# A change to a kernel

A Trainium2 kernel in raw Bass. Each change is traced through the code before it is run; then its result is given, and at the end why.

## The inputs

From the reference program:

~~~python
D_MODEL = 1024
BATCH = 1
SEQ = 2048
DEPTH = 2
N_A_LAYERS = DEPTH // 2
N_B_LAYERS = DEPTH - N_A_LAYERS
CONV_WIDTH = 3
N_HEADS = 8
HEAD_DIM = 64
ATT_WIDTH = N_HEADS * HEAD_DIM
Q_BLOCK = 128
RMS_EPS = 1e-6
DEPTH_2 = 1
D_MIX = 1024
POOL_WINDOWS = (2, 4, 8, 16)
POOL_WIDTH = 512
POOL_GROUP = POOL_WIDTH // len(POOL_WINDOWS)
N_KV_HEADS = 2
ATTN_WIDTH = N_HEADS * HEAD_DIM
KV_WIDTH = N_KV_HEADS * HEAD_DIM
N_IDX_HEADS = 8
IDX_DIM = 64
TOPK_MAX = 256
ROPE_THETA = 10000.0
EPS = 1e-6
SPLITS = (POOL_WIDTH, POOL_WIDTH, ATTN_WIDTH, KV_WIDTH, KV_WIDTH, ATTN_WIDTH,
          N_IDX_HEADS * IDX_DIM, IDX_DIM, N_IDX_HEADS)
D_IN_PROJ = 2888
_drawn_inputs = setup_inputs
def setup_inputs(seed=0):
    out = dict(first_inputs(seed))
    for name, value in second_inputs(seed + 1).items():
        if name != "x":
            out[name + "_2"] = value
    return out
def setup_inputs(seed=0):
    import zlib
    import numpy as np
    out = dict(_drawn_inputs(seed))
    spreads = {}
    factors = {'norm_kv': 6.591, 'norm_b': 6.823, 'b_ada_2': 5.373, 'q_norm_w_2': 8.0, 'k_norm_w_2': 8.0}
    for name, (base, spread) in spreads.items():
        noise = np.random.default_rng([zlib.crc32(name.encode()), seed]).standard_normal(out[name].shape)
        drawn = base * np.exp(spread * noise) if base else spread * noise
        out[name] = __import__('jax').numpy.asarray(drawn.astype(out[name].dtype))
    for name, factor in factors.items():
        out[name] = (out[name] * factor).astype(out[name].dtype)
    return out
~~~

## The kernel

This version passes the check below. Parts that the changes do not touch are left out, as marked.

~~~python
import math
import concourse.bass as bass
import numpy as np
from concourse import mybir
from collections import namedtuple
from contextlib import ExitStack, contextmanager
F32 = mybir.dt.float32
F32R = mybir.dt.float32r
ALU = mybir.AluOpType
ACT = mybir.ActivationFunctionType
P = 128
SEQ, DM = 2048, 1024
TILES = SEQ // P
KC = DM // P
NT = SEQ // 512
# ... lines 16 to 19 left out
    def sb(self, name, shape, dt=F32):
        return self.ctx.enter_context(self.nc.sbuf_tensor("s_" + name, shape, dt, side=self.side))
    def ps(self, name, shape, dt=F32):
# ... lines 23 to 26 left out
PART = HALF_SEQ // 2
# ... lines 28 to 46 left out
def load_pair(eng, raw, landed, w_in_a, g):
# ... lines 48 to 50 left out
    for slot, of in ((M.A11_B11, one[0]), (M.A21, two[0]), (M.A22_T4, two[1]), (M.A12_B21, one[1])):
        eng.dma_start(raw[:, slot], of).then_inc(landed, 16)
def phase_mixer(nc, sem, x, norm_a, w_in_a, conv_a, w_out_a, ident, xt_hi, xt_lo, early_raw, late_raw, x_late, y_t, y_out, space, landed, split, next_product, acc, pt, rows):
# ... lines 54 to 64 left out
    with ExitStack() as ctx:
        al = Alloc(nc, ctx)
# ... lines 67 to 84 left out
        first = al.sb("mx_first", [P, PART])
# ... lines 86 to 94 left out
        ps = [*(of[:].rearrange("p (a n) -> p a n", a=2) for of in acc), *(of[:].rearrange("p a k n -> p a (k n)") for of in pt)]
        x_in = [sem(f"nx_x_in{j}") for j in range(2)]
        norm_in, ready = sem("nx_norm_in"), sem("nx_ready")
        squared, rooted, inverted, normed = sem("nx_squared"), sem("nx_rooted"), sem("nx_inverted"), sem("nx_normed")
        transposed, taken, made = sem("nx_transposed"), sem("nx_taken"), sem("nx_made")
        early_hi, early_lo = sem("nx_early_hi"), sem("nx_early_lo")
        row_in, col_in, row_squared, row_rooted, row_inverted, row_normed = (sem("mx_row_" + of) for of in ("in", "col_in", "squared", "rooted", "inverted", "normed"))
# ... lines 102 to 104 left out
        cw_in, summed, hi_done, lo_done, product = sem("mx_cw_in"), sem("mx_summed"), sem("mx_hi_done"), sem("mx_lo_done"), sem("mx_product")
# ... lines 106 to 131 left out
        def _(sp):
# ... lines 133 to 157 left out
            def load_next(part):
                sp.wait_ge(lo_done, MULTS * (END + part))
                sp.dma_start(raw[part][:].rearrange("p (c a) k n -> p c (a k n)", a=2),
                             w_out_a.rearrange("(h c p) n -> h p c n", h=2, p=P)[part]).then_inc(w_in[part], 16)
# ... lines 162 to 209 left out
        def _(act):
            nc.scalar.preload_act_table(ACT.Sqrt)
            act.wait_ge(ready, 3)
            def square(i):
                j = i % 2
                act.wait_ge(x_in[j], 32 * (i // 2 + 1))
                for s in range(2):
# ... lines 217 to 219 left out
                    nc.scalar.activation(xn[:, j, s], xin[:, j, s], ACT.Square, accum_out=ss[:, j, s:s + 1]).then_inc(squared, 1)
                    act.wait_ge(squared, 2 * i + s + 1)
                    nc.scalar.activation(root[:, j, s:s + 1], ss[:, j, s:s + 1], ACT.Sqrt, bias=eps, scale=1.0 / DM).then_inc(rooted, 1)
# ... lines 223 to 243 left out
            def split_hi(g, m):
                if m in (M.A11_B11, M.A12_B21, M.A22_T4):
                    act.wait_ge(w_in[g % 2], 64 * (g // 2 + 1))
                else:
                    act.wait_ge(summed, 4 * g + (1, 2, 3, 4)[(M.S1_T1, M.S2_T2, M.S3_T3, M.S4_B22).index(m)])
# ... lines 249 to 263 left out
            def keep_first(g):
# ... lines 265 to 267 left out
                nc.scalar.activation(first[:], bank_of(ps, g, M.A11_B11), ACT.Copy).then_inc(first_kept, 1)
# ... lines 269 to 313 left out
        def _(dve):
            def norm(i):
                j = i % 2
                for s in range(2):
                    dve.wait_ge(rooted, 2 * i + s + 1)
# ... lines 319 to 321 left out
            def factors(w, done, before, b12):
                nc.vector.tensor_tensor(w[:, M.S1_T1], b12, w[:, M.A11_B11], ALU.subtract).then_inc(done, 1)
                nc.vector.tensor_tensor(w[:, M.S3_T3], w[:, M.S4_B22], b12, ALU.subtract).then_inc(done, 1)
                dve.wait_ge(done, before + 2)
                nc.vector.tensor_tensor(w[:, M.S2_T2], w[:, M.S4_B22], w[:, M.S1_T1], ALU.subtract).then_inc(done, 1)
                dve.wait_ge(done, before + 3)
# ... lines 328 to 353 left out
            def add_up(g, n):
# ... lines 355 to 358 left out
                if n == 1:
                    dve.wait_ge(summed, 4 * g + 1)
# ... lines 361 to 363 left out
                if n == 3:
                    dve.wait_ge(summed, 4 * g + 2)
                    ins = nc.vector.tensor_tensor(w[:, M.S4_B22], w[:, M.A12_B21], w[:, M.S2_T2], ALU.subtract)
                ins.then_inc(summed, 1)
# ... lines 368 to 379 left out
            def combine(g, m):
# ... lines 381 to 384 left out
                if m == M.S2_T2:
                    dve.wait_ge(first_kept, g + 1)
                    nc.vector.tensor_tensor(u2[:], b, first[:], ALU.add).then_inc(u2_made, 1)
# ... lines 388 to 390 left out
                if m == M.A12_B21:
                    nc.vector.tensor_tensor(upper[:, 0:PART], b, first[:], ALU.add).then_inc(c11_left, 1)
# ... lines 393 to 541 left out
    def at(name, offset, slot, shape, dt=F32):
# ... lines 543 to 545 left out
def make_factors(nc, dve, slot, done, before, b12):
# ... lines 547 to 549 left out
    dve.wait_ge(done, before + 2)
    nc.vector.tensor_tensor(slot(M.S2_T2), slot(M.S4_B22), slot(M.S1_T1), ALU.subtract).then_inc(done, 1)
    dve.wait_ge(done, before + 3)
    nc.vector.tensor_tensor(slot(M.A22_T4), slot(M.S2_T2), slot(M.A12_B21), ALU.subtract).then_inc(done, 1)
class ProjectSpace:
    MOD = 3 * DM // 2
    STEPS = 2 * KC
    AHEAD_BLOCKS = ((slice(0, 3), slice(3, KH)), (slice(0, KH),))
    def __init__(self, nc, sem, at_hi):
        KB = 1024
        S, UNIT = 8 * KB, P // 2
        hi, lo, rest = (at_hi + n * MULTS * S for n in range(3))
        block = [P, KH, PART]
        def at(name, offset, shape, dt=F32):
# ... lines 564 to 568 left out
        self.first, self.u2 = (at(of, hi + 3 * S + (4 + 2 * n) * KB, [P, PART]) for n, of in enumerate(("first", "u2")))
# ... lines 570 to 581 left out
        self.scale, self.c_col, self.ones, self.oa_small = small[:, 0:2 * KC], small[:, 2 * KC:3 * KC], small[:, 3 * KC:3 * KC + 1], small[:, 3 * KC + 1:]
        self.w_in, self.norms_in = [sem(f"pb_w_in{j}") for j in range(2)], sem("pb_norms_in")
        self.scaled, self.summed, self.w_hi_done, self.w_lo_done = sem("pb_scaled"), sem("pb_summed"), sem("pb_w_hi"), sem("pb_w_lo")
# ... lines 585 to 599 left out
    def scale_weights(self, nc, act, g, half):
        M = Strassen
        act.wait_ge(self.w_in[g % 2], 64 * (g // 2 + 1))
        act.wait_ge(self.norms_in, 32)
        first, last = ((M.A11_B11, M.A21), (M.A12_B21, M.A22_T4))[half]
# ... lines 605 to 608 left out
    def add_up(self, nc, dve, g, n):
# ... lines 610 to 614 left out
        if n == 1:
            dve.wait_ge(self.summed, 4 * g + 1)
# ... lines 617 to 619 left out
        if n == 3:
            dve.wait_ge(self.summed, 4 * g + 2)
            ins = nc.vector.tensor_tensor(w[:, M.S4_B22], w[:, M.A12_B21], w[:, M.S2_T2], ALU.subtract)
        ins.then_inc(self.summed, 1)
    def split_hi(self, nc, act, g, m):
        act.wait_ge(self.summed, 4 * (g + 1))
# ... lines 626 to 669 left out
def out_a_programs(nc, sem, x, y_t, y_stored, ident, space, landed, split, product, acc, pt, x1, h_late, proj, weights, norms, c_in, w_ada, b_ada, mod_kept):
# ... lines 671 to 681 left out
    added, squared, rooted = sem("oa_added"), sem("oa_squared"), sem("oa_rooted")
# ... lines 683 to 691 left out
    def sync(sp):
# ... lines 693 to 704 left out
        for n in range(TILES):
# ... lines 706 to 718 left out
            if n == 9:
# ... lines 720 to 723 left out
                with nc.allow_non_contiguous_dma(reason="a norm's weight, once"):
                    for which, norm in enumerate(norms):
                        sp.dma_start(proj.scale[:, which * KC:which * KC + KC], norm.rearrange("(k p) -> p k", p=P)).then_inc(proj.norms_in, 16)
# ... lines 727 to 731 left out
    def gpsimd(pool):
        nc.gpsimd.memset(eps, EPS).then_inc(ready, 1)
        nc.gpsimd.memset(proj.ones, 1.0).then_inc(proj.mod_ready, 1)
# ... lines 735 to 737 left out
    def scalar(act):
# ... lines 739 to 746 left out
        def stats(n):
# ... lines 748 to 752 left out
            nc.scalar.activation(xn[:, j], xin[:, j], ACT.Square, accum_out=ss[:, j:j + 1]).then_inc(squared, 1)
            act.wait_ge(squared, n + 1)
            nc.scalar.activation(root[:, j:j + 1], ss[:, j:j + 1], ACT.Sqrt, bias=eps, scale=1.0 / DM).then_inc(rooted, 1)
# ... lines 756 to 798 left out
    def vector(dve):
# ... lines 800 to 808 left out
        def norm(n):
            j = n % DEEP
            dve.wait_ge(rooted, n + 1)
# ... lines 812 to 880 left out
def project_programs(nc, sem, proj, acc, pt, weights, h_late, out_t, mod_kept, mod_row, next_space):
# ... lines 882 to 892 left out
    first, u2, u3, upper, lower, mod, ones, MOD = proj.first, proj.u2, proj.u3, proj.upper, proj.lower, proj.mod, proj.ones, proj.MOD
    u4 = upper[:, PART:]
    sums, turned = ([of[:].rearrange(f"{dims} -> p a ({inner})", a=2) for of in banks] for banks, dims, inner in ((acc, "p (a n)", "n"), (pt, "p a k n", "k n")))
    ps = [sums[0], turned[0], sums[1], turned[1]]
# ... lines 897 to 970 left out
    def scalar(act):
# ... lines 972 to 981 left out
        def keep_first(g):
# ... lines 983 to 985 left out
            nc.scalar.activation(first[:], bank_of(ps, g, M.A11_B11), ACT.Copy).then_inc(first_kept, 1)
# ... lines 987 to 1020 left out
    def vector(dve):
# ... lines 1022 to 1029 left out
        def combine(g, m):
# ... lines 1031 to 1034 left out
            if m == M.S2_T2:
                dve.wait_ge(first_kept, g + 1)
                nc.vector.tensor_tensor(u2[:], b, first[:], ALU.add).then_inc(u2_made, 1)
# ... lines 1038 to 1042 left out
            if m == M.A12_B21:
                nc.vector.tensor_tensor(upper[:, 0:PART], b, first[:], ALU.add).then_inc(c11_left, 1)
# ... lines 1045 to 1133 left out
class SecondOutSpace:
    AC = 4
    DEEP = 4
    EARLY = 2
    def __init__(self, nc, sem, right):
        at, KB, AC, D = nc.alloc_sbuf_tensor_at, 1024, self.AC, self.DEEP
# ... lines 1140 to 1143 left out
        base = nc.sbuf_base + 2 * KC * SEQ * 4
# ... lines 1145 to 1149 left out
        self.norms, self.norms_s = (at("s_pr_" + of, [P, 2], F32, offset=base + 44 * KB + 256 + n * 32) for n, of in enumerate(("norms", "norms_s")))
# ... lines 1151 to 1158 left out
        self.cols_in, self.norms_in, self.scale_made = sem("ob_cols_in"), sem("pr_norms_in"), sem("ob_scale_made")
# ... lines 1160 to 1183 left out
HD = 64
HEADS = 8
CHUNK = 512
class FirstHeads:
    def __init__(self, nc, sem, base):
# ... lines 1189 to 1203 left out
    def load_first(self, sp, kvqg_t, stored, product, before):
# ... lines 1205 to 1207 left out
        sp.wait_ge(product, before + M.S2_T2 + 1)
# ... lines 1209 to 1216 left out
    def split_first_high(self, nc, act, product, before):
        act.wait_ge(product, before)
# ... lines 1219 to 1230 left out
def phase_stick(nc, sem, kvqg_t, o_t, ident, loaded, space, w_out_b, x1, mod_row, norm_w, head_norms):
# ... lines 1232 to 1267 left out
    with ExitStack() as ctx:
        al = Alloc(nc, ctx)
# ... lines 1270 to 1300 left out
        def _(sp):
# ... lines 1302 to 1321 left out
            with nc.allow_non_contiguous_dma(reason="a few values of each channel, once"):
                for n, of in enumerate((mod_row[DM:2 * DM], norm_w, mod_row[0:DM])):
                    sp.dma_start(space.cols[:, n], of.rearrange("(k p) -> p k", p=P)).then_inc(space.cols_in, 16)
                for n, of in enumerate(head_norms):
                    w = of.rearrange("(p a) -> p a", a=1)
                    for at in range(0, P, 32):
                        half = at % HD
                        sp.dma_start(space.norms[at:at + 32, n:n + 1], w[half:half + 32]).then_inc(space.norms_in, 16)
                        sp.dma_start(space.norms_s[at:at + 32, n:n + 1], w[half ^ 32:(half ^ 32) + 32]).then_inc(space.norms_in, 16)
# ... lines 1331 to 1360 left out
        def _(act):
            def split(n, pair, piece):
                j, cols = pair % 2, piece_cols(piece)
                if n == 0:
                    return
                if pair >= 2:
                    act.wait_ge(z_ready, 2 * EACH * (pair - 1))
                act.wait_ge(k_in[piece], 16 * (pair + 1))
                nc.scalar.activation(k_hi[:, j, cols], k_raw[:, cols], ACT.Copy).then_inc(kh_done, 1)
                act.wait_ge(q_in[piece], 16 * (pair + 1))
                nc.scalar.activation(q_hi[:, j, cols], q_raw[:, cols], ACT.Copy).then_inc(qh_done, 1)
# ... lines 1372 to 1414 left out
        def _(dve):
            dve.wait_ge(edge_set, 1)
            def split(n, pair, piece):
                j, cols = pair % 2, piece_cols(piece)
                if n:
                    dve.wait_ge(kh_done, n + 1)
                    nc.vector.tensor_tensor(loaded.k_lo_of(pair)[:, cols], k_raw[:, cols], k_hi[:, j, cols].bitcast(F32), ALU.subtract).then_inc(kl_done, 1)
                    dve.wait_ge(qh_done, n + 1)
                    nc.vector.tensor_tensor(q_lo[:, j, cols], q_raw[:, cols], q_hi[:, j, cols].bitcast(F32), ALU.subtract).then_inc(ql_done, 1)
                dve.wait_ge(v_in[piece], 16 * (pair + 1))
                if pair:
                    dve.wait_ge(v_turned, n - PIECES + 1)
                nc.vector.tensor_tensor(v_step[:, cols], v_raw[:, j, cols], v_raw[:, j, 1 + cols.start:1 + cols.stop],
                                        ALU.subtract).then_inc(stepped, 1)
# ... lines 1429 to 1457 left out
            for t in range(-2, U + 2):
# ... lines 1459 to 1475 left out
                if t > -2:
                    for c in chores_at(t):
                        split(*c)
        @block.tensor
        def _(pe):
            def scores(u):
# ... lines 1482 to 1489 left out
                for m, (q, k) in enumerate(((q_high, k_high), (q_high, k_low), (q_low, k_high))):
                    for s in range(2):
                        rows_s = slice(s * HD, s * HD + HD)
# ... lines 1493 to 1517 left out
            def weigh(u):
# ... lines 1519 to 1524 left out
                for c in range(0, n, P):
                    for s in range(2):
                        rows_s = slice(s * HD, s * HD + HD)
# ... lines 1528 to 1540 left out
def phase_out_b(nc, sem, space, x1, o_t, kvqg_t, norm_f, ident, xf, xt_hi, xt_lo, xt_raw, next_w, next_ps):
    AC, D, EARLY = space.AC, space.DEEP, space.EARLY
    PIECE_TILES = 4
    with ExitStack() as ctx:
        al = Alloc(nc, ctx)
# ... lines 1546 to 1555 left out
        product, added, weighted, squared = sem("ob_product"), sem("ob_added"), sem("ob_weighted"), sem("ob_squared")
# ... lines 1557 to 1597 left out
        def _(act):
# ... lines 1599 to 1603 left out
            def squares(t):
# ... lines 1605 to 1608 left out
                nc.scalar.activation(junk[:], space.x_of(t), ACT.Square, accum_out=ss[:, j, 0:1]).then_inc(squared, 1)
                act.wait_ge(squared, 2 * t + 1)
                nc.scalar.activation(root[:, j, 0:1], ss[:, j, 0:1], ACT.Sqrt, bias=eps, scale=1.0 / DM).then_inc(rooted1, 1)
                act.wait_ge(weighted, t + 1)
                nc.scalar.activation(junk[:], y[:, j], ACT.Square, accum_out=ss[:, j, 1:2]).then_inc(squared, 1)
# ... lines 1614 to 1638 left out
        def _(dve):
# ... lines 1640 to 1648 left out
            def first_inverse(t):
# ... lines 1650 to 1653 left out
                dve.wait_ge(squared, 2 * t + 2)
                nc.vector.tensor_scalar(mean, ss[:, j, 1:2], r1[:, j:j + 1], 1.0 / DM, ALU.mult, ALU.mult).then_inc(averaged, 1)
            def norm(t):
# ... lines 1657 to 1669 left out
            for i in range(STEPS):
# ... lines 1671 to 1682 left out
                if 0 <= i - 1 < TILES:
                    first_inverse(i - 1)
                    norm(i - 1)
# ... lines 1686 to 1688 left out
        def _(pe):
# ... lines 1690 to 1715 left out
            for i in range(STEPS):
                if i < TILES:
                    multiply(i)
                if 0 <= i - TILES < NT - 1:
# ... lines 1720 to 1724 left out
HALO = max(WINDOWS)
# ... lines 1726 to 1728 left out
ROW_U, ROW_GP, ROW_Q, ROW_K, ROW_V, ROW_GA, ROW_QI, ROW_KI, ROW_WI = (int(r) for r in np.cumsum([0, 512, 512, 512, 128, 128, 512, 512, 64]))
# ... lines 1730 to 1734 left out
class AttentionSpace:
    def __init__(self, nc, sem):
        self.nc, self.sem = nc, sem
    def before_rotation(self, right):
        KB = 1024
        self.k_first = right.sb("sa_k_first", [P, 2, KV_HEADS, P], F32R)
        self.w_mix = self.nc.alloc_sbuf_tensor_at("s_pr_w_mix", [P, len(WINDOWS), P], F32, offset=self.nc.sbuf_top)
        self.pad = right.sb("sa_pad", [P, 32])
        self.ki_qi_q = right.sb("sa_ki_qi_q", [P, 4, SEQ], F32R)
        base = self.nc.sbuf_top
        self.ki_hi, self.ki_lo = self.ki_qi_q[:, 0], self.ki_qi_q[:, 1]
# ... lines 1746 to 1751 stand in the diff
        self.ki_in = [self.sem(f"sa_ki_in{n}") for n in range(len(KEY_PIECES["index"]))]
        self.q_in, self.qi_in = ([self.sem(f"sa_{of}_in{j}") for j in range(2)] for of in ("q", "qi"))
        self.rows_out, self.rows_stored = [self.sem(f"pr_out{j}") for j in range(2)], [0, 0]
        self.last_rows_out = self.sem("pr_last_out")
        self.wi_in, self.k_first_in = self.sem("sa_wi_in"), self.sem("sa_k_first_in")
    def before_selection(self, left):
        KB, at = 1024, self.nc.alloc_sbuf_tensor_at
# ... lines 1759 to 1762 left out
        self.out_w += [at(f"s_oc_w_arg{n}", [P, DM], F32R, offset=from_arg + (8 * n + 4) * KB) for n in range(6)]
        from_k, self.k_hi = place("sa_k_hi", [P, KV_HEADS, SEQ], F32R)
        self.k_lo = left.sb("sa_k_lo", [P, KV_HEADS, SEQ], F32R)
        self.out_w += [at(f"s_oc_w_k{n}", [P, DM], F32R, offset=from_k + (8 * n + 4) * KB) for n in range(4)]
        self.out_w_hi, self.out_w_lo = self.out_w[0:KC], self.out_w[KC:]
        of_low = [from_arg + (8 * n + 4) * KB for n in range(2, 6)] + [from_k + (8 * n + 4) * KB for n in range(4)]
# ... lines 1769 to 1771 left out
        self.out_m, self.out_g = (at(f"s_oc_{of}_raw", [P, 2, KC, P], F32, offset=from_score + (n + 1) * 8 * KB) for n, of in enumerate("mg"))
# ... lines 1773 to 1784 left out
def load_queries(sp, to, landed, b, first, rot_hi, rot_lo):
    for half, of in enumerate((rot_hi, rot_lo)):
        rows = of[first:first + 512, :].rearrange("(h d) (t n) -> t d h n", d=HD, n=P)
        sp.dma_start(to[half * HD:half * HD + HD, b % 2].bitcast(F32), rows[ORDER[b]]).then_inc(landed[b % 2], 16)
def load_keys(sp, space, kind, piece, rot_hi, rot_lo):
    cols = slice(*KEY_PIECES[kind][piece])
    of = [(ROT_KI, space.ki_hi, space.ki_lo)] if kind == "index" else [(ROT_K + HD * g, space.k_hi[:, g], space.k_lo[:, g]) for g in range(KV_HEADS)]
    landed = (space.ki_in if kind == "index" else space.k_in)[piece]
    for row, hi, lo in of:
        for half in range(2):
            rows = slice(half * HD, half * HD + HD)
            sp.dma_start(hi[rows, cols].bitcast(F32), rot_hi[row:row + HD, cols]).then_inc(landed, 16)
            sp.dma_start(lo[rows, cols].bitcast(F32), rot_lo[row:row + HD, cols]).then_inc(landed, 16)
def phase_project_rotate(nc, sem, w_in, xt_hi, xt_lo, w_pool, pool_scale, cos_t, sin_t, inv_count, p_t, mix_t, rot_hi, rot_lo, space, first, first_ps):
# ... lines 1799 to 1801 left out
    order = []
    for n in range(4):
        order += [("norm", ROW_Q + P * n, P, 0), ("plain", ROW_GP + P * n, P, None)]
    order += [("norm", ROW_K, P, 1), ("plain", ROW_V, P, None)]
    for n in range(4):
        order += [("pool", ROW_U + P * n, P, n), ("turn", ROW_QI + P * n, P, None)]
        order += [("plain", ROW_GA + P * n, P, None)] if n < 2 else []
    order += [("turn", ROW_KI, TAIL, None)] + [("plain", ROW_GA + P * n, P, None) for n in range(2, 4)]
    gates = [first + P * n for first in (ROW_GP, ROW_GA) for n in range(4)]
    assert sum(c for _, _, c, _ in order) == D_PROJ
    B = len(order)
    assert order[B - 1][0] == order[B - 2][0] == "plain" and order[B - 1][1] in gates
    posts = {b: n for n, b in enumerate(b for b in range(B) if order[b][0] != "plain")}
    norms_of = {b: n for n, b in enumerate(b for b in range(B) if order[b][0] == "norm")}
    pools_of = {b: n for n, b in enumerate(b for b in range(B) if order[b][0] == "pool")}
    turned_rows = {b: (HD if order[b][1] == ROW_KI else P) for b in posts if b not in pools_of}
    loads_of, at = {}, 0
    for b in turned_rows:
        at += turned_rows[b] // 32
        loads_of[b] = at
    def outputs(b):
        kind, first, cols, g = order[b]
        if kind == "pool":
            return [(stage[:, b % 2], mix_t[g * P:g * P + P, :])]
        if kind == "plain":
            return [(stage[:, b % 2], p_t[first:first + P, :])]
        to = {True: ROT_Q + first - ROW_Q, first >= ROW_K: ROT_K + first - ROW_K, first >= ROW_QI: ROT_QI + first - ROW_QI}[True]
        rows = turned_rows[b]
        rest = [(stage[rows:cols, b % 2], p_t[first + rows:first + cols, :])] if rows < cols else []
        return rest + [(rot[0:rows].bitcast(F32), rot_hi[to:to + rows, :]), (stage[0:rows, b % 2], rot_lo[to:to + rows, :])]
    outs_of, stored = {}, space.rows_stored
    turned_blocks = {b: n for n, b in enumerate(turned_rows)}
    with ExitStack() as ctx:
        al = Alloc(nc, ctx)
        raw, w_hi, w_lo = first.next_raw, first.next_hi, [first.next_lo, al.sb("pr_w_lo1", [P, KC, P], F32R)]
        stage = al.sb("pr_stage", [P, 2, SEQ])
        cos, sin, work, wide, w_mix = space.cos, space.sin, space.work, space.wide, space.w_mix
        rot = al.sb("pr_rot", [P, SEQ], F32R)
        al.sb("pr_kept", [P, (first.next_end - nc.sbuf_base) // 4])
        scale = al.sb("pr_scale", [P, WIDTHS])
# ... lines 1842 to 1853 stand in the diff
        for b in range(B - 1):
            stored[b % 2] += len(outputs(b))
            outs_of[b] = stored[b % 2]
        N_CONST = 16 * 5
        block = ctx.enter_context(nc.Block())
        def q_scale(b):
            return -HD ** -0.5 if order[b][1] < ROW_K else 1.0
        def wide_free(eng, b):
            before = [c for c in range(b) if c in norms_of or c in pools_of]
            if before and before[-1] in norms_of:
# ... lines 1864 to 1869 stand in the diff
                _, first, cols, _ = order[b]
                sp.wait_ge(lo_done, b)
                sp.dma_start(raw[:, :, 0:cols], w_in[:, first:first + cols].rearrange("(k p) n -> p k n", p=P)).then_inc(w_loaded, 16)
            def load_swapped(b):
                sp.wait_ge(left, b + 1)
                if posts[b]:
                    sp.wait_ge(posted, posts[b])
                for to in range(0, turned_rows[b], 32):
                    sp.dma_start(work[to:to + 32, :, 0:HALF],
                                 stage[to ^ 32:(to ^ 32) + 32, b % 2].rearrange("p (c n) -> p c n", c=2)).then_inc(xs_in, 16)
            load(1)
            sp.dma_start(cos[:], cos_t).then_inc(const_in, 16)
# ... lines 1882 to 1887 left out
            for b in range(B):
                if b and b + 2 < B:
                    load(b + 2)
                if b in turned_rows:
                    load_swapped(b)
            last_turned = max(turned_rows)
            sp.wait_ge(posted, posts[last_turned] + 1)
            sp.wait_ge(mixed, WIDTHS)
            for b in range(last_turned - 1, last_turned + 1):
                sp.wait_ge(out_done[b % 2], 16 * outs_of[b])
# ... lines 1898 to 1902 left out
            for g in range(KV_HEADS):
                for half in range(2):
                    for n, of in enumerate((rot_hi, rot_lo)):
                        sp.dma_start(space.k_first[half * HD:half * HD + HD, n, g].bitcast(F32), of[ROT_K + HD * g:ROT_K + HD * g + HD, 0:P]).then_inc(space.k_first_in, 16)
            load_queries(sp, space.qi_two, space.qi_in, FIRST_SELECTING + 1, ROT_QI, rot_hi, rot_lo)
            load_queries(sp, space.q_two, space.q_in, 1, ROT_Q, rot_hi, rot_lo)
            (src, dst), = outputs(B - 1)
            sp.wait_ge(left, B - 1 + NT)
            sp.dma_start(dst, src).then_inc(space.last_rows_out, 16)
# ... lines 1912 to 1921 stand in the diff
                elif b in posts:
                    pool.wait_ge(rot_lo_done, turned_blocks[b] + 1)
                pool.wait_ge(left, b + 1)
                for src, dst in outputs(b):
                    nc.gpsimd.dma_start(dst, src).then_inc(out_done[b % 2], 16)
        @block.scalar
        def _(act):
            nc.scalar.preload_act_table(ACT.Sqrt)
            def split(b):
                cols = order[b][2]
                act.wait_ge(w_loaded, 16 * (b + 1))
                if b >= 2:
                    act.wait_ge(product, b - 1)
                nc.scalar.activation(w_hi[b % 2][:, :, 0:cols], raw[:, :, 0:cols], ACT.Copy).then_inc(hi_done, 1)
            def leave(b):
                cols = order[b][2]
                act.wait_ge(product, b + 1)
                if b >= 2:
                    act.wait_ge(out_done[b % 2], 16 * outs_of[b - 2])
                gate = order[b][1] in gates
                nc.scalar.activation(stage[0:cols, b % 2], ps[b % 2][0:cols], ACT.Silu if gate else ACT.Copy).then_inc(left, 1)
                if b in norms_of:
# ... lines 1944 to 1949 stand in the diff
                    nc.scalar.activation(wide[:], ps[b % 2][:], ACT.Sqrt, bias=eps[:], scale=1.0 / HD).then_inc(rooted, 1)
                if b in pools_of:
                    g = order[b][3]
                    act.wait_ge(const_in, N_CONST)
                    act.wait_ge(mixed, pools_of[b] + 1)
                    nc.scalar.activation(stage[:, b % 2], ps[b % 2][:], ACT.Copy, scale=scale[:, g:g + 1]).then_inc(blended, 1)
# ... lines 1956 to 1966 stand in the diff
                if b:
                    leave(b - 1)
                if b + 1 < B:
                    split(b + 1)
                if b:
                    behind(b - 1)
            if B - 2 in turned_rows:
                take_high(B - 2)
            act.wait_ge(out_done[(B - 1) % 2], 16 * outs_of[B - 3])
            for t in range(NT):
                act.wait_ge(product, B + t)
                cols = slice(t * 512, t * 512 + 512)
                nc.scalar.activation(stage[:, (B - 1) % 2, cols], ps[(B - 1) % 2][:, cols], ACT.Silu).then_inc(left, 1)
        @block.vector
        def _(dve):
# ... lines 1982 to 1986 left out
            def split(b):
                cols = order[b][2]
                dve.wait_ge(hi_done, b + 1)
                nc.vector.tensor_tensor(w_lo[b % 2][:, :, 0:cols], raw[:, :, 0:cols], w_hi[b % 2][:, :, 0:cols].bitcast(F32), ALU.subtract).then_inc(lo_done, 1)
            def rotate(b):
                kind, _, _, norm = order[b]
                rows = turned_rows[b]
                def halves(t):
                    return t.rearrange("p (c n) -> p c n", c=2)
                a, s, r = halves(stage[0:rows, b % 2]), work[0:rows, :, 0:HALF], halves(wide[0:rows])
                c_v, s_v = halves(cos[0:rows]), halves(sin[0:rows])
                dve.wait_ge(left, b + 1)
                dve.wait_ge(xs_in, 16 * loads_of[b])
                if kind == "turn":
                    nc.vector.tensor_tensor(s, s, s_v, ALU.mult).then_inc(done, 1)
                    nc.vector.tensor_tensor(a, a, c_v, ALU.mult).then_inc(done, 1)
                    count[0] += 2
                    dve.wait_ge(done, count[0])
                    nc.vector.tensor_tensor(a, a, s, ALU.add).then_inc(posted, 1)
                    return
                dve.wait_ge(first.norms_in, 16 * 16)
                dve.wait_ge(squared, norms_of[b] + 1)
                for c in range(2):
                    nc.vector.scalar_tensor_tensor(s[:, c], s[:, c], norms_s[:, norm:norm + 1], s_v[:, c], ALU.mult, ALU.mult).then_inc(done, 1)
                    nc.vector.scalar_tensor_tensor(a[:, c], a[:, c], norms[:, norm:norm + 1], c_v[:, c], ALU.mult, ALU.mult).then_inc(done, 1)
                dve.wait_ge(rooted, norms_of[b] + 1)
                nc.vector.reciprocal(wide[:], wide[:]).then_inc(done, 1)
                count[0] += 5
# ... lines 2015 to 2020 stand in the diff
                u = stage[:, b % 2]
                dve.wait_ge(left, b + 1)
                dve.wait_ge(posted, posts[b])
                wide_free(dve, b)
                for c in range(2):
# ... lines 2026 to 2038 left out
                    first = 0
                    if c == 0:
                        first = HALO
                        then(nc.vector.tensor_tensor(wide[:, 0:HALO], work[:, now, HALO:2 * HALO], inv[:, g], ALU.mult))
                        then(nc.vector.tensor_tensor(wide[:, 0:HALO], wide[:, 0:HALO], u[:, 0:HALO], ALU.subtract))
                    ins = nc.vector.scalar_tensor_tensor(wide[:, at + first:at + HALF], work[:, now, HALO + first:], 1.0 / w, u[:, at + first:at + HALF],
                                                         ALU.mult, ALU.subtract)
                    if c == 0:
                        then(ins)
                    else:
                        ins.then_inc(posted, 1)
            def take_low(b):
                rows, n = turned_rows[b], turned_blocks[b]
                low = stage[0:rows, b % 2]
# ... lines 2053 to 2064 stand in the diff
                    rotate(b - 1)
# ... lines 2066 to 2074 stand in the diff
                for t in range(NT):
                    ins = nc.tensor.matmul(ps[b % 2][:, t * 512:t * 512 + 512], w_mix[:, order[b][3], :], wide[:, t * 512:t * 512 + 512], start=True, stop=True)
                ins.then_inc(mixed, 1)
            for b in range(B):
                cols = order[b][2]
                pe.wait_ge(lo_done, b + 1)
                if b >= 2:
                    pe.wait_ge(left, b - 1)
                if b - 2 in norms_of:
                    pe.wait_ge(rooted, norms_of[b - 2] + 1)
                if b - 2 in pools_of:
                    pe.wait_ge(blended, pools_of[b - 2] + 1)
                if b == B - 1:
                    for t in range(NT):
                        for k in range(KC):
                            for m, (w, a) in enumerate(split_pass_list(w_hi, w_lo, xt_hi, xt_lo)):
                                ins = nc.tensor.matmul(ps[b % 2][:, t * 512:(t + 1) * 512], w[b % 2][:, k, :], a[:, k, t * 512:(t + 1) * 512],
                                                       start=(k == 0 and m == 0), stop=(k == KC - 1 and m == 2))
                        ins.then_inc(product, 1)
                    break
                for k in range(KC):
                    if k == KC - 1 and b - 1 in pools_of:
# ... lines 2097 to 2103 stand in the diff
                            ins = nc.tensor.matmul(ps[b % 2][0:cols, t * 512:(t + 1) * 512], w[b % 2][:, k, 0:cols], a[:, k, t * 512:(t + 1) * 512],
                                                   start=(k == 0 and m == 0), stop=(k == KC - 1 and m == 2))
                ins.then_inc(product, 1)
def normal_point(share):
    low, high = -8.0, 8.0
    for _ in range(60):
# ... lines 2110 to 2112 left out
def phase_select_attend(nc, sem, p_t, rot_hi, rot_lo, bit_int, bit_val, half_powers, rank_row, inverse_t, mix_t, ident, space, w_out):
    GROUP, WIDE = 512, 1024
    FAR = 1e30
    LOWEST = -3e38
# ... lines 2117 to 2130 left out
    P_DEEP, R_DEEP, DEEP, BANKS = 3, 3, 3, 5
# ... lines 2132 to 2236 left out
    with ExitStack() as ctx:
        al = Alloc(nc, ctx)
# ... lines 2239 to 2298 left out
        summed = al.sb("sa_summed", [1, 1])
# ... lines 2300 to 2306 left out
        sampled, meant, squared, sd_ready, guessed = sem("sa_sampled"), sem("sa_meant"), sem("sa_squared"), sem("sa_sd_ready"), sem("sa_guessed")
        moved_on = sem("sa_moved_on")
        counted, moved, signed, turned_up = sem("sa_counted"), sem("sa_moved"), sem("sa_signed"), sem("sa_turned_up")
# ... lines 2310 to 2321 left out
        def _(sp):
# ... lines 2323 to 2330 left out
            def bring_inverse(qb):
# ... lines 2332 to 2337 left out
                for side in range(2):
                    sp.dma_start(spread[side * HD:side * HD + HD], inverse_t.rearrange("(c s) q -> s c q", s=2)[side].partition_broadcast(HD)).then_inc(spread_in, 16)
# ... lines 2340 to 2370 left out
        def _(pool):
# ... lines 2372 to 2404 left out
            def start_search(b):
                i, j = place_of(b), b % 2
                pool.wait_ge(squared, i + 1)
# ... lines 2408 to 2456 left out
            def find_rank(b):
# ... lines 2458 to 2468 left out
                nc.gpsimd.tensor_copy(reported[:], summed[:]).then_inc(selected, 1)
# ... lines 2470 to 2502 left out
        def _(act):
# ... lines 2504 to 2537 left out
            def square(b):
# ... lines 2539 to 2542 left out
                nc.scalar.activation(junk_a[:, 0:n], score[:, b % AHEAD, 0:n], ACT.Square, bias=minus_mean[:], accum_out=squares[:]).then_inc(squared, 1)
                act.wait_ge(squared, i + 1)
# ... lines 2545 to 2579 left out
            nc.scalar.activation(w_idx[:], turn[turn_of["weights",] % 2][:, 0:TILES * IDX_HEADS].rearrange("p (t h) -> p t h", h=IDX_HEADS), ACT.Copy,
                                 scale=HD ** -0.5 * IDX_HEADS ** -0.5 * SMALL).then_inc(wi_left, 1)
# ... lines 2582 to 2621 left out
        def _(dve):
# ... lines 2623 to 2633 left out
            def mask(qb, h, m):
# ... lines 2635 to 2645 left out
                before = -LOWEST
                if m:
                    dve.wait_ge(masked, masks[qb, h, m - 1] + 1)
                    before = low_top[:, s % DEEP, side, m - 1:m]
                nc.vector.tensor_tensor_reduce(out=arg[:, s % DEEP, side, at:at + w], in0=pr[p % BANKS][:, 0:w], in1=bias[:, qb % 2, at:at + w], scale=1.0,
                                               scalar=before, op0=ALU.add, op1=ALU.min, accum_out=low_top[:, s % DEEP, side, m:m + 1]).then_inc(masked, 1)
# ... lines 2652 to 2715 left out
            def search(qb):
# ... lines 2717 to 2726 left out
                before = done[0]
                with dve.Fori(0, BITS) as i:
                    nc.vector.tensor_scalar(cand[:], pref[:], bit_i[:, bass.ds(i, 1)], flip[:, 0:1], ALU.bitwise_or, ALU.bitwise_xor).then_inc(searched, 1)
                    dve.wait_ge(searched, i * 4 + (before + 1))
                    nc.vector.tensor_scalar(ge, s, cand[:].bitcast(F32), None, ALU.is_ge, ALU.add, accum_out=tally[:, 0:1]).then_inc(searched, 1)
                    dve.wait_ge(searched, i * 4 + (before + 2))
                    nc.vector.tensor_scalar(kept[:], tally[:, 0:1], float(TOP), bit_f[:, bass.ds(i, 1)], ALU.is_ge, ALU.mult).then_inc(searched, 1)
                    dve.wait_ge(searched, i * 4 + (before + 3))
                    nc.vector.tensor_tensor(pref[:], pref[:], kept[:], ALU.bitwise_or).then_inc(searched, 1)
                    dve.wait_ge(searched, i * 4 + (before + 4))
# ... lines 2737 to 2830 left out
        def _(pe):
# ... lines 2832 to 2844 left out
            def scores(kind, qb, h, m):
# ... lines 2846 to 2857 left out
                if n >= BANKS:
                    was, b, head, part = products[n - BANKS]
                    if was == "index":
                        pe.wait_ge(relu_done, relus[b, head, part] + 1)
                    else:
                        pe.wait_ge(masked, masks[b, head, part] + 1)
# ... lines 2864 to 2922 left out
def phase_out_2(nc, sem, space, xf, mix_t, p_t, inverse_t, gate_row, out):
# ... lines 2924 to 2929 left out
    with ExitStack() as ctx:
        al = Alloc(nc, ctx)
# ... lines 2932 to 2951 left out
        def _(sp):
# ... lines 2953 to 2969 left out
            for side in range(2):
                sp.dma_start(space.spread[side * HD:side * HD + HD], inverse_t.rearrange("(c s) q -> s c q", s=2)[side].partition_broadcast(HD)).then_inc(spread_in, 16)
# ... lines 2972 to 3002 left out
        def _(dve):
            def split(t):
                j = t % DEEP
                dve.wait_ge(m_in[j], 48 * (t // DEEP))
                nc.vector.tensor_tensor(m_raw[:, j], m_raw[:, j], g_raw[:, j], ALU.mult).then_inc(gated, 1)
                dve.wait_ge(gated, t + 1)
                dve.wait_ge(m_hi_done, t + 1)
                nc.vector.tensor_tensor(lo_of[t % SPLIT], m_raw[:, j], hi_of[t % SPLIT].bitcast(F32), ALU.subtract).then_inc(m_lo_done, 1)
# ... lines 3011 to 3056 left out
def program(nc, a):
# ... lines 3058 to 3069 left out
        def sem(name):
            taken.append(nc.alloc_semaphore(name=name))
            return taken[-1]
# ... lines 3073 to 3076 left out
        al = Alloc(nc, ctx)
        return al.sb(name + "_hi", [P, KC, SEQ], F32R), al.sb(name + "_lo", [P, KC, SEQ], F32R)
    with ExitStack() as ctx, semaphores() as seam:
        ident = Alloc(nc, ctx).sb("ident", [P, P])
        first_heads = FirstHeads(nc, seam, nc.sbuf_base)
        with ExitStack() as first, semaphores() as sem:
# ... lines 3083 to 3090 left out
            split, product = [sem("oa_y_hi"), sem("oa_y_lo")], sem("oa_product")
# ... lines 3092 to 3096 left out
            out_a = out_a_programs(nc, sem, a["x"][0], y_t, (y_out, 16 * 2 * KC), ident, space, landed, split, product, acc, pt, x1, h_late, proj,
# ... lines 3098 to 3121 left out
def shape_constants():
# ... lines 3123 to 3125 left out
    cos, sin = np.cos(angle), np.sin(angle)
# ... lines 3127 to 3142 left out
~~~

## The check

Each version is built for the chip and then run in the instruction-level simulator with its race detector on. The run must end, and the outputs must be finite and agree with the reference within bounds. A version can fail by a data race, a semaphore race, a deadlock, NaN or inf, wrong values, a read of memory that it has not written, or a refusal by the build. The simulator fills memory that was never written with NaN and refuses most reads of bytes that still belong to an earlier tile.

## Change 1, to the kernel above

~~~diff
--- before.py
+++ after.py
@@ -1746,6 +1746,7 @@
         self.qi_two, self.q_two = (self.ki_qi_q[:, n].rearrange("p (j h n) -> p j h n", j=2, n=P) for n in (2, 3))
         self.cos, self.sin, self.wide = (self.nc.alloc_sbuf_tensor_at("s_pr_" + of, [P, SEQ], F32, offset=base + n * 8 * KB)
                                          for n, of in enumerate(("cos", "sin", "wide")))
+        self.wide_lo = self.nc.alloc_sbuf_tensor_at("s_pr_wide_lo", [P, SEQ], F32R, offset=base + 16 * KB)
         self.work = self.nc.alloc_sbuf_tensor_at("s_pr_work", [P, 2, HALO + SEQ // 2], F32, offset=base + 24 * KB)
         self.wi_raw = [self.nc.alloc_sbuf_tensor_at(f"s_sa_wi_raw{j}", [IDX_HEADS, SEQ // 2], F32, offset=base + n * KB) for j, n in enumerate((4, 12))]
         self.out_w = [self.nc.alloc_sbuf_tensor_at(f"s_oc_w_ki{n}", [P, DM], F32R, offset=base + n * 4 * KB) for n in range(6)]
@@ -1842,12 +1843,13 @@
         inv = al.sb("pr_inv", [P, WIDTHS, HALO])
         norms, norms_s = first.norms, first.norms_s
         eps = al.sb("pr_eps", [P, 1])
-        ones = al.sb("pr_ones", [P, P])
+        ones = al.sb("pr_ones", [P, P], F32R)
+        ones_f = wide[:, 0:P]
         ps = [first_ps, al.ps("pr_ps1", [P, SEQ])]
         w_loaded, hi_done, lo_done = first.next_in, first.next_hi_done, first.next_lo_done
         product, left = sem("pr_product"), sem("pr_left")
         const_in, ones_ready, done, xs_in = sem("pr_const_in"), sem("pr_ones_ready"), sem("pr_chain"), sem("pr_xs_in")
-        squared, summed, rooted = sem("pr_squared"), sem("pr_summed"), sem("pr_rooted")
+        squared, squares_hi, squares_lo, summed, rooted = (sem("pr_" + of) for of in ("squared", "squares_hi", "squares_lo", "summed", "rooted"))
         posted, mixed, blended = sem("pr_posted"), sem("pr_mixed"), sem("pr_blended")
         out_done = space.rows_out
         rot_hi_done, rot_lo_done = sem("pr_rot_hi"), sem("pr_rot_lo")
@@ -1864,6 +1866,10 @@
                 eng.wait_ge(posted, posts[before[-1]] + 1)
             elif before:
                 eng.wait_ge(mixed, pools_of[before[-1]] + 1)
+        def rot_free(eng, b):
+            if turned_blocks[b]:
+                before = list(turned_rows)[turned_blocks[b] - 1]
+                eng.wait_ge(out_done[before % 2], 16 * outs_of[before])
         @block.sync
         def _(sp):
             def load(b):
@@ -1912,10 +1918,10 @@
         @block.gpsimd
         def _(pool):
             nc.gpsimd.memset(eps[:], EPS).then_inc(ones_ready, 1)
-            nc.gpsimd.memset(ones[:], 0.0).then_inc(ones_ready, 1)
+            nc.gpsimd.memset(ones_f, 0.0).then_inc(ones_ready, 1)
             pool.wait_ge(ones_ready, 2)
             for h in range(2):
-                nc.gpsimd.memset(ones[h * HD:h * HD + HD, h * HD:h * HD + HD], 1.0).then_inc(ones_ready, 1)
+                nc.gpsimd.memset(ones_f[h * HD:h * HD + HD, h * HD:h * HD + HD], 1.0).then_inc(ones_ready, 1)
             for b in range(B - 1):
                 if b in pools_of:
                     pool.wait_ge(blended, pools_of[b] + 1)
@@ -1944,6 +1950,10 @@
                     wide_free(act, b)
                     act.wait_ge(left, b + 1)
                     nc.scalar.activation(wide[:], stage[:, b % 2], ACT.Square).then_inc(squared, 1)
+                    act.wait_ge(squared, norms_of[b] + 1)
+                    act.wait_ge(ones_ready, 5)
+                    rot_free(act, b)
+                    nc.scalar.activation(rot[:], wide[:], ACT.Copy).then_inc(squares_hi, 1)
             def behind(b):
                 if b in norms_of:
                     act.wait_ge(summed, norms_of[b] + 1)
@@ -1956,11 +1966,10 @@
             def take_high(b):
                 rows, n = turned_rows[b], turned_blocks[b]
                 act.wait_ge(posted, posts[b] + 1)
-                if n:
-                    before = list(turned_rows)[n - 1]
-                    act.wait_ge(out_done[before % 2], 16 * outs_of[before])
+                rot_free(act, b)
                 nc.scalar.activation(rot[0:rows], stage[0:rows, b % 2], ACT.Copy, scale=q_scale(b)).then_inc(rot_hi_done, 1)
             act.wait_ge(ones_ready, 4)
+            nc.scalar.activation(ones[:], ones_f, ACT.Copy).then_inc(ones_ready, 1)
             for b in range(B):
                 if b - 2 in turned_rows:
                     take_high(b - 2)
@@ -2015,6 +2024,9 @@
                 dve.wait_ge(done, count[0])
                 then(nc.vector.tensor_tensor(a, a, s, ALU.add))
                 nc.vector.tensor_tensor(a, a, r, ALU.mult).then_inc(posted, 1)
+            def take_low_squares(b):
+                dve.wait_ge(squares_hi, norms_of[b] + 1)
+                nc.vector.tensor_tensor(space.wide_lo[:], wide[:], rot[:].bitcast(F32), ALU.subtract).then_inc(squares_lo, 1)
             def pool(b):
                 g = order[b][3]
                 w = WINDOWS[g]
@@ -2053,12 +2065,14 @@
                 dve.wait_ge(rot_hi_done, n + 1)
                 nc.vector.scalar_tensor_tensor(low.bitcast(F32R), low, q_scale(b), rot[0:rows].bitcast(F32), ALU.mult, ALU.subtract).then_inc(rot_lo_done, 1)
             for b in range(B + 1):
-                if b + 1 < B:
-                    split(b + 1)
                 if b == 1:
                     dve.wait_ge(const_in, N_CONST)
                 if b - 2 in turned_rows:
                     take_low(b - 2)
+                if b - 1 in norms_of:
+                    take_low_squares(b - 1)
+                if b + 1 < B:
+                    split(b + 1)
                 if b - 1 in pools_of:
                     pool(b - 1)
                 elif b - 1 in posts:
@@ -2066,9 +2080,10 @@
         @block.tensor
         def _(pe):
             def sum_squares(b):
-                pe.wait_ge(squared, norms_of[b] + 1)
-                for t in range(NT):
-                    ins = nc.tensor.matmul(ps[b % 2][:, t * 512:t * 512 + 512], ones[:], wide[:, t * 512:t * 512 + 512], start=True, stop=True)
+                pe.wait_ge(squares_lo, norms_of[b] + 1)
+                for part, of in enumerate((rot, space.wide_lo)):
+                    for t in range(NT):
+                        ins = nc.tensor.matmul(ps[b % 2][:, t * 512:t * 512 + 512], ones[:], of[:, t * 512:t * 512 + 512], start=part == 0, stop=part == 1)
                 ins.then_inc(summed, 1)
             def pool_mix(b):
                 pe.wait_ge(posted, posts[b] + 1)
@@ -2097,7 +2112,7 @@
                         pool_mix(b - 1)
                     if k == KC // 2 and b - 1 in norms_of:
                         if b == 1:
-                            pe.wait_ge(ones_ready, 4)
+                            pe.wait_ge(ones_ready, 5)
                         sum_squares(b - 1)
                     for m, (w, a) in enumerate(split_pass_list(w_hi, w_lo, xt_hi, xt_lo)):
                         for t in range(NT - 1 if b == 0 else 0, NT):
~~~

### Trace

1. The diff in order.
   - `wide_lo`: new F32R tensor [128, 2048] at `base + 16 * KB`.
   - `ones` becomes F32R; `ones_f` is a view of `wide[:, 0:P]`; semaphores `squares_hi` and `squares_lo` are added.
   - `rot_free`: a wait on `out_done` for the previous turned block.
   - GpSimd: the memsets go to `ones_f`.
   - `leave`: after Square come waits and a Copy of `wide` into `rot`. `take_high` uses `rot_free`. One ACT copy makes `ones` and raises `ones_ready` to 5.
   - DVE: `take_low_squares`; `split(b + 1)` moves behind the two low splits.
   - PE: `sum_squares` takes two passes over `rot` and `wide_lo`; the first-use wait becomes 5.

2. Addresses. `cos`, `sin` and `wide` lie at base + 0, 8 and 16 KB, and `work` at 24 KB. So `wide_lo` occupies exactly the 8 KB of `wide`. Does that destroy data still wanted? `take_low_squares` reads `wide` and `rot` and writes the same element positions, a plain in-place subtract; both inputs are SBUF fp32, so the Vector engine runs it at one element per cycle and no half runs ahead. The next user of `wide` is the Sqrt in `behind`, which overwrites all of it from PSUM after `summed`. The squares are therefore not needed after the split. The alias is usable.

3. Setup of `ones`. GpSimd: eps gives 1, zero of `ones_f` gives 2, the wait is for 2, and two memsets give 4. The squares [0:64, 0:64] and [64:128, 64:128] become 1.0, the rest 0. ACT waits for 4, copies to `ones`, and gives 5. PE waits for 5 at b = 1. Can another increment meet a wait early? Only GpSimd contributes the first four, and the fifth needs the fourth. No.
   Are the borrowed bytes free when the block opens? `wide` sits in the 32 KB of `ki_qi_q` allocated for this phase, and SP loads `cos` into the same 32 KB with no wait in the printed code. Whether an earlier phase leaves traffic there lies in unprinted lines; none printed shows it.

4. Reuse of those bytes by Square(0). The ACT Copy reads `wide[:, 0:128]`; Square(0) later writes all of it. `act.wait_ge(ones_ready, 5)` comes only after Square, so does anything order the pair? `leave(0)` issues `stage` Copy, increments `left`, then `act.wait_ge(left, b + 1)`. That Copy stands behind the ones Copy on the same queue, and the Trainium skill's PSUM page says the ScalarE queue is strict FIFO. When `left` is 1, the older ACT read is behind it. The GpSimd writes are covered by the wait for 4. The pair is ordered.

5. The squares at b = 0. Square raises `squared` to 1; ACT waits for 1 before Copy reads `wide`, closing the same-engine read-after-write. `rot_free(act, 0)`: `turned_blocks[0]` is 0, no wait. Copy raises `squares_hi` to 1. DVE at its b = 1 waits for 1, subtracts, raises `squares_lo` to 1. PE at b = 1, k = 4 waits for it, and through it for `rot` and for `left` 1, so ACT has finished reading `ps[0]` before the sums overwrite it.

6. PSUM groups. Part 0 writes four 512-column banks with start, part 1 adds to the same four with stop. One group per bank, each clearing its own bank. The main product at b = 1 runs in `ps[1]`, other banks. `ins` ends as the last matmul, and the tensor-engine page states that matmuls complete in program order, so `summed` covers every read of `rot` and `wide_lo`. All operands are F32R and written as F32R by ACT or DVE. Hi plus lo retains the squares closely, and 0 and 1 are exact, so values stay near the fp32 sum.

7. Reuse of `rot`. Middle trip b = 2: the previous turned block is 0. ACT ran `take_high(0)` at its iteration 2, and `leave(2)` comes at iteration 3. `rot_free` waits `out_done[0]` at `16 * outs_of[0]`; GpSimd issues those stores after `rot_lo_done` 1, so both the DVE read and the DMA read of `rot` are over. Block 2's own stores cannot yet count, as they need its later `posted`. Could `take_high(2)` overwrite `rot` under PE's sums? It waits `posted`, which follows `rooted`, which follows `summed`. No.
   `wide` at b = 2: `wide_free` waits for `posted` of block 0, past its last read as `r`.

8. Deadlock by the moved `split`. DVE iteration 0: `split(1)` waits `hi_done` 2 from ACT iteration 0. Iteration 1: `squares_hi` 1 comes from `leave(0)`, which needs only `product` 1 and the `ones` copy; ACT then runs `split(2)`, DVE follows, `lo_done` 3. ACT's `behind(0)` needs `summed` 1, from PE b = 1, which needs `lo_done` 2 and `squares_lo` 1; both exist. DVE `rotate(0)` then gets `rooted`.
   Iteration 2: `take_low(0)` waits `take_high(0)`, which waits `posted` 1 from DVE iteration 1. `split(3)` follows after ACT's `leave(1)` and `split(3)`, needing `product` 2. PE b = 3 waits for `lo_done` 4. Every edge points backwards.
   Iteration 3: `leave(2)` waits on block 0's stores, freed by `take_low(0)` in DVE iteration 2, before DVE reaches `take_low_squares(2)`. No cycle.

9. Last trips. Norm blocks are 0, 2, 4, 6, 8; the order has B = 23, turns at 11, 14, 17, 19, 20. DVE iteration 21: `take_low(19)` waits `take_high(19)`, ACT iteration 21, whose `posted` came from DVE iteration 20 and whose `rot_free` wants block 17's stores, long issued. Then `split(22)` wants ACT's `split(22)`, behind `leave(20)`, which wants block 18's stores after `blended` from ACT iteration 19. It moves. `load(b + 2)` waits `lo_done`, delayed but not circular.
   At the end `load_queries` writes `qi_two`, the bytes of `wide`. It follows `mixed` 4 and the last `posted`; `wide_lo`'s final PE read was for block 8, before its `posted`.

10. Space and names: `ones` stays 512 bytes per partition, `wide_lo` is placed, not grown; five names unpack five semaphores. `rot_free` uses `turned_blocks` and `outs_of`, both filled before the block; the norm blocks are in `turned_rows`.

11. No fault was met. The riskiest access is Square(0) writing over `ones_f` bytes, closed by `act.wait_ge(left, b + 1)` on the in-order ACT queue, with the in-place `wide_lo` next, closed by `squares_hi` and `summed`. The forecast is that the version passes, with the unprinted users of the borrowed bytes as the remaining doubt.

Verdict before the run: it passes the check (chance of passing: 86 in 100).

### Result

The version passed the check. It also gave the right result on a Trainium2 chip.

## Why change 1 passed

A near version failed with a data race:

~~~text
RaceCondition: Single-core race (core 0)
WRITE(s_pr_stage) without proper synchronization with prior op READ(s_pr_stage) that updates pr_xs_in to 16, but this WRITE only waited on pr_xs_in >= 0 since its last clear or decrement (32 increments before that are not counted). The prior op is SDMA packets on HWDGE queue of SP (qSPDynamicHW) engines 0,1,2,3,4,5,6,7,8,9,10,11,12,13,14,15 (#534 on engine 0).
[cut]
~~~

From that version to this one:

~~~diff
--- before.py
+++ after.py
@@ -2014,6 +2014,9 @@
                     nc.vector.tensor_tensor(a, a, s, ALU.add).then_inc(posted, 1)
                     return
+                dve.wait_ge(first.norms_in, 16 * 16)
+                dve.wait_ge(squared, norms_of[b] + 1)
                 for c in range(2):
                     nc.vector.scalar_tensor_tensor(s[:, c], s[:, c], norms_s[:, norm:norm + 1], s_v[:, c], ALU.mult, ALU.mult).then_inc(done, 1)
+                    nc.vector.scalar_tensor_tensor(a[:, c], a[:, c], norms[:, norm:norm + 1], c_v[:, c], ALU.mult, ALU.mult).then_inc(done, 1)
                 dve.wait_ge(rooted, norms_of[b] + 1)
                 nc.vector.reciprocal(wide[:], wide[:]).then_inc(done, 1)
@@ -2022,11 +2025,5 @@
                 then(nc.vector.tensor_tensor(a, a, s, ALU.add))
                 nc.vector.tensor_tensor(a, a, r, ALU.mult).then_inc(posted, 1)
-            def turn_own(b):
-                norm = order[b][3]
-                a, c_v = (t.rearrange("p (c n) -> p c n", c=2) for t in (stage[:, b % 2], cos[:]))
-                dve.wait_ge(first.norms_in, 16 * 16)
-                dve.wait_ge(squared, norms_of[b] + 1)
-                for c in range(2):
-                    nc.vector.scalar_tensor_tensor(a[:, c], a[:, c], norms[:, norm:norm + 1], c_v[:, c], ALU.mult, ALU.mult).then_inc(done, 1)
+            def take_low_squares(b):
                 dve.wait_ge(squares_hi, norms_of[b] + 1)
                 nc.vector.tensor_tensor(space.wide_lo[:], wide[:], rot[:].bitcast(F32), ALU.subtract).then_inc(squares_lo, 1)
@@ -2074,5 +2071,5 @@
                     take_low(b - 2)
                 if b - 1 in norms_of:
-                    turn_own(b - 1)
+                    take_low_squares(b - 1)
                 if b + 1 < B:
                     split(b + 1)
~~~

The easiest place to break is `stage`. For a norm block, SP's `load_swapped` reads `stage[to ^ 32:(to ^ 32) + 32, b % 2]` into `work` by DMA, while DVE multiplies the same slot in place. Both may start after `left`, so `left` orders neither against the other.

Here the multiply stands in `rotate`, after `dve.wait_ge(xs_in, 16 * loads_of[b])`. For block 0 that is 128 / 32 = 4 loads, so the wait is for 64. The new `take_low_squares`, called earlier, reads `wide` and `rot` and writes only `space.wide_lo`; it leaves `stage` alone.

The near version put the `a` multiply into `turn_own`, called before `split` and `rotate`, with waits on `norms_in` and `squared` only. The message matches: a WRITE of `s_pr_stage` that had waited only on `pr_xs_in >= 0`, against a DMA READ that raises it to 16, likely block 0's first swap load. Moving the `a` multiply, one line run for both halves, back behind the wait removes the pair.

The rule comes from the code's semaphores and the message. The DMA page of the Trainium skill adds that only the full increment means a DMA is done.

The trace in hindsight. The forecast was right, but no step tested the `stage` reads of `load_swapped` against the multiply that `xs_in` protects; the trace relied silently on `rotate` being unchanged. Steps 2, 4 and 7 close the risks of the borrowed bytes.

Step 3 is false in "SP loads `cos` into the same 32 KB with no wait in the printed code": `load(1)` comes first on SP and holds `sp.wait_ge(lo_done, b)`, so at least `lo_done` 1.

The doubt about earlier users of those bytes rested on left-out lines. The simulator run found no race there, and the chip run gave the right result.

To carry over. When a chain on the Vector engine is split so that part of it runs earlier, check that each in-place write still follows the wait for DMAs that read the same buffer, here `xs_in` for `stage`.
